# A change to a kernel

A Trainium2 kernel in Tile for eight cores. Each change is traced through the code before it is run; then its result is given, and at the end why.

## The inputs

From the reference program:

~~~python
D_MODEL = 1024
BATCH = 1
SEQ = 512
DEPTH = 2
N_META = 16
BLOCK = 128
HEAD_DIM = 64
RWKV_WIDTH = D_MODEL // 2
FOX_WIDTH = D_MODEL - RWKV_WIDTH
RWKV_HEADS = RWKV_WIDTH // HEAD_DIM
FOX_HEADS = FOX_WIDTH // HEAD_DIM
D_FF = 2816
LORA_DECAY = 64
LORA_A = 64
LORA_V = 32
LORA_G = 160
NORM_EPS = 1e-6
LNX_EPS = 64e-5
NEG_INF = -1e30
N_RWKV_COLS = 3 * RWKV_WIDTH + LORA_DECAY + LORA_A + LORA_G
N_FOX_COLS = 3 * FOX_WIDTH + FOX_HEADS
N_COLS = N_RWKV_COLS + N_FOX_COLS
kernel_name = 'hybrid_rwkv7_fox_macaron_trunk'
_drawn_inputs = setup_float32
def setup_float32(seed: int = 0) -> dict:
    key = jax.random.key(0)
    ks = jax.random.split(key, 24)
    f32 = jnp.float32
    def nrm(k, shape, scale):
        return jax.random.normal(k, shape, f32) * scale
    def unif(k, shape, lo, hi):
        return jax.random.uniform(k, shape, f32, lo, hi)
    dm1 = DEPTH - 1
    return {
        'x': nrm(ks[0], (BATCH, SEQ, D_MODEL), 1.0),
        'meta_tokens': nrm(ks[1], (N_META, D_MODEL), 1.0),
        'norm_gains': 1.0 + nrm(ks[2], (DEPTH, 6, D_MODEL), 0.02),
        'ffn_w_in': nrm(ks[3], (DEPTH, 2, D_MODEL, 2 * D_FF), D_MODEL ** -0.5),
        'ffn_w_out': nrm(ks[4], (DEPTH, 2, D_FF, D_MODEL), D_FF ** -0.5),
        'w_in': nrm(ks[5], (DEPTH, D_MODEL, N_COLS), D_MODEL ** -0.5),
        'w_in_vres': nrm(ks[6], (dm1, D_MODEL, LORA_V), D_MODEL ** -0.5),
        'shift_mu': unif(ks[7], (DEPTH, N_RWKV_COLS), 0.0, 1.0),
        'shift_mu_vres': unif(ks[8], (dm1, LORA_V), 0.0, 1.0),
        'decay_up': nrm(ks[9], (DEPTH, LORA_DECAY, RWKV_WIDTH), 0.1),
        'decay_bias': unif(ks[10], (DEPTH, RWKV_WIDTH), -6.0, -1.0),
        'iclr_up': nrm(ks[11], (DEPTH, LORA_A, RWKV_WIDTH), 0.5 * LORA_A ** -0.5),
        'iclr_bias': nrm(ks[12], (DEPTH, RWKV_WIDTH), 0.1),
        'gate_up': nrm(ks[13], (DEPTH, LORA_G, RWKV_WIDTH), LORA_G ** -0.5),
        'vres_up': nrm(ks[14], (dm1, LORA_V, RWKV_WIDTH), 0.5 * LORA_V ** -0.5),
        'vres_bias': 1.0 + nrm(ks[15], (dm1, RWKV_WIDTH), 0.1),
        'k_k': 0.85 + nrm(ks[16], (DEPTH, RWKV_WIDTH), 0.02),
        'k_a': 1.0 + nrm(ks[17], (DEPTH, RWKV_WIDTH), 0.02),
        'r_k': nrm(ks[18], (DEPTH, RWKV_HEADS, HEAD_DIM), 0.1),
        'ln_x_w': 1.0 + nrm(ks[19], (DEPTH, RWKV_WIDTH), 0.02),
        'ln_x_b': nrm(ks[20], (DEPTH, RWKV_WIDTH), 0.02),
        'forget_bias': unif(ks[21], (DEPTH, FOX_HEADS), 1.0, 6.0),
        'fox_out_gain': 1.0 + nrm(ks[22], (DEPTH, FOX_WIDTH), 0.02),
        'w_out': nrm(ks[23], (DEPTH, D_MODEL, D_MODEL), D_MODEL ** -0.5),
    }
def setup_float32(seed=0):
    import zlib
    import numpy as np
    out = dict(_drawn_inputs(seed))
    spreads = {}
    factors = {'shift_mu_vres': 29.776,
     'iclr_bias': 3.054,
     'vres_bias': 142.48,
     'k_k': 29.22,
     'k_a': 5.579,
     'ln_x_w': 27.061,
     'ln_x_b': 59.755,
     'fox_out_gain': 12.986,
     'w_in_vres': 8.0,
     'vres_up': 8.0}
    for name, (base, spread) in spreads.items():
        noise = np.random.default_rng([zlib.crc32(name.encode()), seed]).standard_normal(out[name].shape)
        drawn = base * np.exp(spread * noise) if base else spread * noise
        out[name] = __import__('jax').numpy.asarray(drawn.astype(out[name].dtype))
    for name, factor in factors.items():
        out[name] = (out[name] * factor).astype(out[name].dtype)
    return out
def setup_inputs():
    return {k: jnp.asarray(v).astype(jnp.bfloat16) for k, v in setup_float32(0).items()}
~~~

## The kernel

This version passes the check below. Parts that the changes do not touch are left out, as marked.

~~~python
import math
import numpy as np
import ml_dtypes
import concourse.bass as bass
import concourse.tile as tile
from concourse import mybir
BF = mybir.dt.bfloat16
F16 = mybir.dt.float16
F32 = mybir.dt.float32
I32 = mybir.dt.int32
AF = mybir.ActivationFunctionType
OP = mybir.AluOpType
AX = mybir.AxisListType
GROUPS = [list(range(8))]
NG = 2
TG = 264
TC = 33
C = 88
NCH = 3
NEG = -1e30
EXH = math.exp(-0.5)
def input_shard_spec():
# ... lines 23 to 40 left out
def _constants():
    P = 128
# ... lines 43 to 67 left out
    cols = [ident, mean, blk, cen, lnw, epsw, np.tile(strict, (1, 3)), np.tile(incl, (1, 3)), np.tile(low, (1, 3)), neg, rst]
    return np.concatenate(cols, axis=1).astype(ml_dtypes.bfloat16)
ET = mybir.EngineType
class Lazy:
    def __init__(self, make, tile):
        self.make, self.tile = make, tile
    def __getitem__(self, i):
        return Lazy(lambda: self.make()[i], self.tile)
    def rearrange(self, *a, **k):
        return Lazy(lambda: self.make().rearrange(*a, **k), self.tile)
    def unsqueeze(self, *a):
        return Lazy(lambda: self.make().unsqueeze(*a), self.tile)
    def to_broadcast(self, *a):
        return Lazy(lambda: self.make().to_broadcast(*a), self.tile)
class Buf:
    def __init__(self, base=()):
        self.writers, self.readers, self.users, self.real, self.base = [], [], [], None, base
        self.owner = self.bank = None
class Op:
    def __init__(self, eng, stream, prio, call):
        self.eng, self.stream, self.prio, self.call = eng, stream, prio, call
        self.deps, self.after, self.end, self.extra, self.rate = set(), [], None, 0.0, None
        self.where, self.psum = (eng,), False
class Plan:
    SYNC = 0.19
    SLACK = 0.05
    LEAD = 6.0
    TAX = {("copy", "DVE"): 0.08, ("tensor_copy", "DVE"): 0.08, ("tensor_tensor", "POOL"): 0.4}
    WARM = 3500
    WARM_FROM = 8.0
    idle = None
    filled = 0
    CAP = {"main": 4, "side": 2}
    def __init__(self):
        self.ops, self.tags, self.stream, self.prio = [], {}, None, 1
        self.cols, self.banked, self.lines, self.engines = {}, [], {}, {}
    def tile(self, pool, bufs, shape, dt, name, tag):
        b = Buf()
        chain = self.tags.setdefault(tag, [])
        chain.append((b, bufs))
        def make():
            if b.real is None:
                b.real = pool.tile(shape, dt, name=name, tag=tag)
            return b.real
        return Lazy(make, (b,))
    def psum(self, pool, dt, name):
        b = Buf()
        b.owner = self.stream
        def make():
            if b.real is None:
                b.real = pool.tile([128, 512 if dt == F32 else 1024], dt, name=name, tag=f"bank{b.bank}")
            return b.real
        self.banked.append(b)
        if name in ("pg", "pu", "pd", "ps", "ptp", "pof"):
            self.lines.setdefault((b.owner, name[:2] in ("pg", "pu", "pd")), []).append(b)
        return Lazy(make, (b,))
    def fixed(self, tile):
        return Lazy(lambda: tile, (Buf(),))
    def record(self, eng, fn, reads, writes):
        op = Op(eng, self.stream, self.prio, fn)
        for b in reads:
            op.deps.update(b.writers)
            b.readers.append(op)
            for c in (b, *b.base):
                c.users.append(op)
        op.wb = list(writes)
        for b in writes:
            op.deps.update(b.readers)
            for o in reversed(b.writers):
                if o.eng == eng:
                    op.deps.add(o)
                    break
            op.deps.discard(op)
            b.writers.append(op)
            for c in (b, *b.base):
                c.users.append(op)
        self.ops.append(op)
        op.what = op.name = getattr(fn, 'what', '')
        return op
    NAMES = {("DVE", "copy"): "tensor_copy", ("ACT", "tensor_copy"): "copy"}
    def engine(self, eng, obj):
        plan = self
        if eng != "FLEX":
            self.engines[eng] = obj
        class Proxy:
            def __getattr__(self, name):
                def call(*args, **kw):
                    ap = [("out", kw["out"])] if "out" in kw else [("", args[0])]
                    outs_ = [ap[0][1]] + ([kw["accum_out"]] if "accum_out" in kw else [])
                    reads = {t for v in (*args, *kw.values()) if isinstance(v, Lazy) and not any(v is w for w in outs_) for t in v.tile}
                    real = lambda v: v.make() if isinstance(v, Lazy) else v
                    def issue():
                        fn = getattr(plan.engines[op.eng], plan.NAMES.get((op.eng, name), name))
                        a = [real(v) for v in args]
                        k = {n: real(v) for n, v in kw.items()}
                        o = k["out"] if "out" in k else a[0]
                        w = 1
                        for d in o.shape[1:]:
                            w *= d
                        if name == "tensor_reduce":
                            w = 1
                            for d in k["in_"].shape[1:]:
                                w *= d
                        aps = [v for v in (*a, *k.values()) if isinstance(v, bass.AP) and v.shape[1:] != [1] and len(v.shape) > 1 and v.shape[1] > 1]
                        small = not op.psum and all(v.dtype in (BF, F16) for v in aps)
                        if op.eng == "DVE":
                            op.rate = 0.00208 if "scan" in name else 0.00104 if not small or name == "scalar_tensor_tensor" else 0.00052 if name == "tensor_tensor" else 0.00026
                        return fn(*a, **k), w
                    issue.what = name
                    psum = any(isinstance(v, Lazy) and t.owner for v in (*args, *kw.values()) if isinstance(v, Lazy) for t in v.tile)
                    where = (eng,)
                    if name in ("copy", "tensor_copy"):
                        where = ("ACT", "DVE")
                    elif eng == "FLEX":
                        where = ("DVE", "POOL")
                    op = plan.record(where[0], issue, reads, {t for v in outs_ if isinstance(v, Lazy) for t in v.tile})
                    op.where, op.psum = where, psum
                    return op
                return call
        return Proxy()
    def cost(self, op, w, start, count=True):
        if op.eng == "PE":
            k = int(start // 3.413)
            full = self.cols.get(k - 1, 0) >= 3060
            hot = full and self.cols.get(k - 2, 0) >= 3060
            c = max(0.03, w * (0.512 if hot else 0.42 if full else 0.833) / 1000)
            if count:
                self.cols[k] = self.cols.get(k, 0) + w
            return c
        if op.eng == "ACT":
            return 0.07 + w * 0.00093
        if op.eng == "DVE":
            return 0.07 + w * (op.rate or 0.00104)
        if op.eng == "POOL" and w:
            return 0.1 + w * 0.0019
        return 0.1
    def issue(self, ready):
# ... lines 205 to 218 left out
        after = {id(o): [] for o in self.ops}
# ... lines 220 to 252 left out
        left = {id(o): len(o.deps) for o in self.ops}
        heads = []
        def add(o):
            at = {}
            for e in o.where:
                t = ready.get(id(o), 0.0)
                for d in o.deps:
                    lat = d.extra + (0.0 if d.eng == e == "PE" else 0.06 if d.eng == e else self.SYNC)
                    t = max(t, d.end + lat)
                at[e] = t
            heads.append((at, o))
# ... lines 264 to 266 left out
        while heads:
            starts = []
            at = min((t for t in bank_at if t is not None), default=None)
            for n, (at_, o) in enumerate(heads):
                b = opens.get(id(o))
                if b is not None and (at is None or held.get(b.owner, 0) >= self.CAP[b.owner[0]]):
                    continue
                best = None
                for e, t in at_.items():
# ... lines 276 to 278 left out
                    if best is None or t + self.TAX.get((o.what, e), 0.0) < best[0]:
                        best = (t + self.TAX.get((o.what, e), 0.0), t, e)
                starts.append((best[1], n, best[2]))
            assert starts, "the recorded programs wait for each other"
            t1, n1, eng = min(starts)
            near = [(tail[id(heads[n][1])] - (t - t1), -order[id(heads[n][1])], t, n) for t, n, e in starts if e == eng and t <= t1 + self.SLACK]
            _, _, t0, n = max(near)
            o = heads.pop(n)[1]
            o.eng = eng
            b = opens.get(id(o))
            if b is not None:
                b.bank = min((k for k in range(7) if bank_at[k] is not None), key=lambda k: (bank_at[k] > t0, -bank_at[k] if bank_at[k] <= t0 else bank_at[k]))
                bank_at[b.bank] = None
                held[b.owner] = held.get(b.owner, 0) + 1
            self.now = t0
            if o.eng == "PE":
                while self.idle is not None:
                    at_ = free.get("PE", 0.0)
                    span = self.cost(o, 256, at_, False)
                    recent = [r for r in recent if r[0] > at_ - 3.413]
                    if at_ + span > t0 or at_ < self.WARM_FROM or sum(r[1] for r in recent) >= self.WARM:
                        break
                    self.idle()
                    self.cost(o, 256, at_)
                    recent.append((at_, 256))
                    free["PE"] = at_ + span
                    self.filled += 1
                recent.append((t0, 0))
            inst, w = o.call()
            o.t = t0; o.wname = ','.join(str(getattr(getattr(b,'real',None),'name','?')) for b in o.wb) if hasattr(o,'wb') else ''; o.inst = getattr(getattr(inst, 'ins', None), 'name', None)
            globals()['LAST'] = self
            if o.eng == "PE":
                recent[-1] = (t0, w)
            o.end = t0 + self.cost(o, w, t0)
            free[o.eng] = o.end
            for b in closes.get(id(o), ()):
                pending[id(b)] -= 1
                if not pending[id(b)]:
                    bank_at[b.bank] = max(u.end for u in b.users) + self.SYNC
                    held[b.owner] -= 1
            for fn in o.after:
                fn(inst)
            for n in after[id(o)]:
                left[id(n)] -= 1
                if not left[id(n)]:
                    add(n)
def kernel(tc, ins, outs):
    nc = tc.nc
    out = outs[0]
    from contextlib import ExitStack
    with ExitStack() as es:
        _body(nc, tc, ins, out, es)
def _body(nc, tc, ins, out, es):
    const = es.enter_context(tc.sbuf_pool(name="const", bufs=1))
    wp = es.enter_context(tc.sbuf_pool(name="weights", bufs=1))
    wf = es.enter_context(tc.sbuf_pool(name="ffnw", bufs=2))
    io = es.enter_context(tc.sbuf_pool(name="io", bufs=1))
    wk_ = es.enter_context(tc.sbuf_pool(name="work", bufs=1))
    w2p = es.enter_context(tc.sbuf_pool(name="work2", bufs=2))
    ps = es.enter_context(tc.psum_pool(name="ps", bufs=1))
    nc.scalar.preload_act_table_set("natural_log_exp_and_others")
    pid = nc.sync.partition_id()
    plan = Plan()
    T, A_, V = plan.engine("PE", nc.tensor), plan.engine("ACT", nc.scalar), plan.engine("DVE", nc.vector)
    G = plan.engine("FLEX", nc.vector)
    plan.engines["POOL"] = nc.gpsimd
    act = A_.activation
    def bank(name, _, dt=F32):
        return plan.psum(ps, dt, name)
    class Work:
        def __init__(self, pool, bufs):
            self.pool, self.bufs = pool, bufs
        def tile(self, shape, dt, name, tag=None):
            g_ = plan.stream[-1]
            return plan.tile(self.pool, self.bufs, shape, dt, name, f"{tag or name}_{g_}")
    wk, w1p, wk2 = Work(wk_, 1), Work(wk_, 1), Work(w2p, 2)
    FFB = ((0, 1, 2, 3), (4, 5, 6, 7))
    FB = ((0, 1), (4, 5))
    SBS = ((2, 3), (6, 7))
# ... lines 358 to 363 left out
    selten = nc.inline_tensor(sel_np.astype(ml_dtypes.bfloat16), name="ksel")
    x, meta = ins["x"], ins["meta_tokens"]
    xt = [wk_.tile([TC, 1024], BF, name=f"xt{g}", tag=("snd_0", "act_1")[g]) for g in range(NG)]
    mt = wk_.tile([TC, 1024], BF, name="mt", tag="snd_1")
    sel = io.tile([TC, 2 * TC], BF, name="sel")
    cst = const.tile([128, cdat.shape[1]], BF, name="cst")
    nc.vector.memset(mt[:], 0.0)
    prev = nc.sync.snap((pid + 7) % 8)
    nc.sync.dma_start(out=xt[0][16:33, :], in_=x[0, bass.ds(pid * 33, 17), :])
    nc.sync.dma_start(out=xt[0][0:16, :], in_=x[0, bass.ds(prev * 33 + 17, 16), :])
    nc.scalar.dma_start(out=mt[0:16, :], in_=meta[:, :])
    nc.sync.dma_start(out=sel[:], in_=selten[bass.ds(pid, 1), :, :].rearrange("o p f -> (o p) f"))
    nc.scalar.dma_start(out=cst[:, 0:256], in_=cten[:, 0:256])
    gr = io.tile([96, 128], BF, name="gr")
    nc.scalar.dma_start(out=gr[:], in_=ins["norm_gains"][:, :, :].rearrange("l i (m p) -> (l i m) p", p=128))
    nc.sync.dma_start(out=xt[1][:], in_=x[0, bass.ds(pid * 33 + 248, 33), :])
    o = 0
    def take(n):
        nonlocal o
        r = cst[:, o : o + n]
        o += n
        return r
# ... lines 386 to 396 left out
    identh_t = const.tile([128, 128], F16, name="identh")
    nc.vector.tensor_copy(out=identh_t[:], in_=ident)
    identh = identh_t[:]
    BC = const.tile([128, 8], F32, name="bc")
    bias_vals = [40.0, -0.5, 0.5 * math.log(65536.0), 1e-6]
    for n_, v in enumerate(bias_vals):
        nc.vector.memset(BC[:, n_ : n_ + 1], v)
    B40, BMH, BLH, BE6 = (BC[:, n_ : n_ + 1] for n_ in range(4))
    WI = [[wf.tile([128, 8, 704], BF, name=f"wi{l}{f}", tag="wi") for f in range(2)] for l in range(2)]
    WO = [[wf.tile([128, 3, 1024], BF, name=f"wo{l}{f}", tag="wo") for f in range(2)] for l in range(2)]
    WP = [wp.tile([128, 8, 768], BF, name=f"wpj{l}") for l in range(2)]
    WX = [wp.tile([128, 1024], BF, name=f"wx{l}") for l in range(2)]
    def order(inst, behind):
        tc.add_manual_dep(
            inst.ins, behind.ins.name, mybir.DependencyInfo(mybir.DependencyClass.Sync, mybir.DependencyReason.DATA), reason="order"
        )
    queue = []
    loads = []
    def tick(inst):
        while loads and plan.now >= loads[0][0]:
            queue.extend(loads.pop(0)[1]())
        if queue:
            order(queue.pop(0)(), inst)
    def ffn_loads(l, f, n=2):
        src, so = ins["ffn_w_in"], ins["ffn_w_out"]
        res = []
        for k in range(0, 8, n):
            for part in range(2):
                res.append(
                    lambda k=k, part=part: nc.sync.dma_start(
                        out=WI[l][f][:, k : k + n, part * 352 : (part + 1) * 352],
                        in_=src[l, f, k * 128 : (k + n) * 128, bass.ds(pid * 352 + part * 2816, 352)].rearrange("(k p) n -> p k n", p=128),
                    )
                )
        for k in range(3):
            n_ = 128 if k < 2 else 96
            res.append(lambda k=k, n_=n_: nc.sync.dma_start(out=WO[l][f][0:n_, k, :], in_=so[l, f, k * 128 : k * 128 + n_, :]))
        return res
    def proj_loads(l):
        w = ins["w_in"]
        res = []
        def cols(dst, n, start):
            res.append(
                lambda: nc.sync.dma_start(
                    out=WP[l][:, :, dst : dst + n],
                    in_=w[l, :, start : start + n].rearrange("(k p) n -> p k n", p=128)
                    if isinstance(start, int)
                    else w[l, :, bass.ds(start, n)].rearrange("(k p) n -> p k n", p=128),
                )
            )
        cols(128, 64, pid * 64 + 1024)
        cols(192, 64 + 64, 1536)
        cols(0, 64, pid * 64)
        cols(64, 64, pid * 64 + 512)
        cols(320, 32, 1664 + 128)
        if l == 1:
            res.append(
                lambda: nc.sync.dma_start(
                    out=WP[l][:, :, 352:384], in_=ins["w_in_vres"][0, :, :].rearrange("(k p) n -> p k n", p=128)
                )
            )
        cols(384, 128, 1664)
        cols(512, 64, pid * 64 + 1824)
        cols(576, 64, pid * 64 + 1824 + 512)
        cols(704, 64, pid * 64 + 1824 + 1024)
        cols(640, 1, pid + 1824 + 1536)
        res.append(lambda: nc.sync.dma_start(out=WX[l][0:64, :], in_=ins["w_out"][l, bass.ds(pid * 64, 64), :]))
        res.append(lambda: nc.sync.dma_start(out=WX[l][64:128, :], in_=ins["w_out"][l, bass.ds(pid * 64 + 512, 64), :]))
        return res
    first_loads = ffn_loads(0, 0)
    for d in first_loads[:-3]:
        d()
    hres = [plan.fixed(const.tile([128, 8, TC], F32, name=f"h{g}")) for g in range(NG)]
    evr = [io.tile([128, 8, 8, TC], F16, name=f"ev{g}") for g in range(NG)]
    rvr = [io.tile([128, 8, 8, TC], F16, name=f"rv{g}") for g in range(NG)]
    ev, rv = [plan.fixed(t) for t in evr], [plan.fixed(t) for t in rvr]
    STT = const.tile([128, 12, 128], BF, name="stt")
    ST = [[plan.fixed(STT)[:, l * 6 + c, :] for c in range(6)] for l in range(2)]
    AQ = [plan.fixed(io.tile([128, NCH, 2, C], BF, name=f"aq{g}")) for g in range(NG)]
    BK = [plan.fixed(io.tile([128, NCH, 2, C], BF, name=f"bk{g}")) for g in range(NG)]
    SAP = [plan.fixed(io.tile([C, NCH, 128], BF, name=f"sap{g}")) for g in range(NG)]
    VF = [plan.fixed(io.tile([128, TG], F16, name=f"vfx{g}")) for g in range(NG)]
    QT = [plan.fixed(io.tile([128, TG], F16, name=f"qt{g}")) for g in range(NG)]
    EL = [plan.fixed(io.tile([128, NCH, C + 1], F32, name=f"el{g}")) for g in range(NG)]
    KSQ = [plan.fixed(io.tile([128, TG], BF, name=f"ksq{g}")) for g in range(NG)]
    RKK = [plan.fixed(io.tile([128, TG], F16, name=f"rkk{g}")) for g in range(NG)]
    KTR = [io.tile([128, NG * TG], F16, name=f"kt{l}") for l in range(2)]
    VFTR = [io.tile([C, 6, 128], F16, name=f"vft{l}") for l in range(2)]
    NCUMR = [io.tile([1, NG * TG], F32, name=f"ncum{l}") for l in range(2)]
    VFIRST = [plan.fixed(io.tile([64, TG], F16, name=f"vfirst{g}")) for g in range(NG)]
    KT, VFT, NCUM = ([[plan.fixed(t[l]) for _ in range(NG)] for l in range(2)] for t in (KTR, VFTR, NCUMR))
    def upto(views, g):
        return Lazy(views[0].make, tuple(t for v in views[: g + 1] for t in v.tile))
    EPSV = const.tile([128, 1], F32, name="epsv")
    ZC = const.tile([128, 1], F16, name="zc")
    nc.vector.memset(ZC[:], 0.0)
    GT, GH = (plan.fixed(const.tile([128, 96], F32, name=n)) for n in ("gt", "gh"))
    def gain(l, i, half=False):
        b = (l * 6 + i) * 8
        return (GH if half else GT)[:, b : b + 8].unsqueeze(2).to_broadcast([128, 8, TC])
    VEC = io.tile([26, 128], BF, name="vec")
    LDT = const.tile([128, 2, 128], BF, name="ld")
    LD = [LDT[:, l, :] for l in range(2)]
    LIT = const.tile([128, 2, 128], BF, name="li")
    LI = [LIT[:, l, :] for l in range(2)]
    LG1T = const.tile([128, 2, 128], BF, name="lg1")
    LG1 = [LG1T[:, l, :] for l in range(2)]
    LG2T = const.tile([128, 2, 128], BF, name="lg2")
    LG2 = [LG2T[:, l, :] for l in range(2)]
    LV = const.tile([128, 128], BF, name="lv")
    VT = plan.fixed(const.tile([128, 26], F32, name="vt"))
    OMV = plan.fixed(const.tile([128, 26], F32, name="omv"))
    B40V = plan.fixed(const.tile([128, 26], F32, name="b40v"))
    NGV = plan.fixed(const.tile([128, 26], F32, name="ngv"))
    RKM = [plan.fixed(const.tile([128, 128], BF, name=f"rkm{l}")) for l in range(2)]
    def load_mixer_consts():
        for t in (VEC, LDT, LIT, LG1T, LG2T, LV):
            nc.gpsimd.memset(t[:], 0.0)
        mu = ins["shift_mu"]
        sy = ac = nc.sync
        few = nc.sync
        sy.dma_start(
            out=VEC[0:2, :].rearrange("l (s d) -> l s d", s=2),
            in_=mu[:, 0:1024].rearrange("l (s n) -> l s n", s=2)[:, :, bass.ds(pid * 64, 64)],
        )
        sy.dma_start(out=VEC[2:4, 0:64], in_=mu[:, bass.ds(pid * 64 + 1024, 64)])
        few.dma_start(out=VEC[2:4, 64:128], in_=mu[:, 1536:1600])
        few.dma_start(out=VEC[4:6, 0:64], in_=mu[:, 1600:1664])
        few.dma_start(out=VEC[4:6, 64:96], in_=mu[:, 1792:1824])
        sy.dma_start(out=VEC[5:6, 96:128], in_=ins["shift_mu_vres"][:, :])
        few.dma_start(out=VEC[6:8, :], in_=mu[:, 1664:1792])
        sy.dma_start(out=VEC[8:10, 0:64], in_=ins["decay_bias"][:, :])
        ac.dma_start(out=VEC[8:10, 64:128], in_=ins["decay_bias"][:, :])
        sy.dma_start(out=VEC[10:12, 64:128], in_=ins["iclr_bias"][:, :])
        ac.dma_start(out=VEC[12:14, 64:128], in_=ins["k_k"][:, :])
        sy.dma_start(out=VEC[14:16, 64:128], in_=ins["k_a"][:, :])
        ac.dma_start(out=VEC[16:18, 64:128], in_=ins["r_k"][:, 0, :])
        sy.dma_start(out=VEC[18:20, 0:64], in_=ins["ln_x_w"][:, :])
        ac.dma_start(out=VEC[18:20, 64:128], in_=ins["fox_out_gain"][:, :])
        sy.dma_start(out=VEC[20:22, 0:64], in_=ins["ln_x_b"][:, :])
        ac.dma_start(out=VEC[23:24, 0:64], in_=ins["vres_bias"][:, :])
        sy.dma_start(out=VEC[24:26, 0:1], in_=ins["forget_bias"][:, :])
        both = lambda k, a, b: ins[k][:, a:b, :].rearrange("l p n -> p l n")
        sy.dma_start(out=LDT[64:128, :, 0:64], in_=both("decay_up", 0, 64))
        sy.dma_start(out=LDT[64:128, :, 64:128], in_=both("decay_up", 0, 64))
        sy.dma_start(out=LIT[0:64, :, 64:128], in_=both("iclr_up", 0, 64))
        sy.dma_start(out=LG1T[:, :, 0:64], in_=both("gate_up", 0, 128))
        sy.dma_start(out=LG2T[64:96, :, 0:64], in_=both("gate_up", 128, 160))
        ac.dma_start(out=LV[96:128, 0:64], in_=ins["vres_up"][0, :, :])
        nc.sync.dma_start(out=cst[:, 256:], in_=cten[:, 256:])
        for d in proj_now[:5]:
            d()
        queue.extend(proj_now[5:])
    for d in first_loads[-3:]:
        d()
    proj_now = proj_loads(0)
    load_mixer_consts()
    def state_memsets():
        def ms(t, v):
            nc.gpsimd.memset(t.make() if isinstance(t, Lazy) else t, v)
        for w_, a, b in ((0, 641, 704), (0, 352, 384), (1, 641, 704)):
            ms(WP[w_][:, :, a:b], 0.0)
        ms(EPSV[0:64, :], 64e-5)
        ms(EPSV[64:128, :], 0.0)
        ms(STT[:], 0.0)
        for l in range(2):
            ms(KTR[l][64:128, :], 0.0)
            ms(RKM[l][:], 1.0)
        for g in range(NG):
            ms(AQ[g][:], 0.0)
            ms(BK[g][:], 0.0)
            ms(SAP[g][:], 0.0)
            ms(VF[g][:], 1.0)
            ms(QT[g][:], 0.0)
            ms(QT[g][64:65, :], 1.0)
            ms(QT[g][96:97, :], 1.0)
            ms(EL[g][:, :, 0:1], 1.0)
            ms(KSQ[g][0:64, :], 0.0)
            ms(RKK[g][0:64, :], 0.0)
    def derive_vectors(behind):
        pv = bank("pv", None, BF)
        T.transpose(pv[:, 0:26], VEC[:], ident[0:26, 0:26]).deps.add(behind)
        V.tensor_copy(out=VT[:], in_=pv[:, 0:26])
        V.tensor_scalar(out=OMV[:], in0=VT[:], scalar1=-1.0, scalar2=1.0, op0=OP.mult, op1=OP.add)
        V.tensor_scalar(out=B40V[:], in0=VT[:], scalar1=40.0, scalar2=None, op0=OP.add)
        V.tensor_scalar(out=NGV[:], in0=VT[:], scalar1=-1.0, scalar2=None, op0=OP.mult)
        for l in range(2):
            V.tensor_scalar(out=RKM[l][:], in0=RKM[l][:], scalar1=VT[:, 16 + l : 17 + l], scalar2=None, op0=OP.mult)
    n_coll = 26
    cc = es.enter_context(
        tc.collective(replica_groups=GROUPS, shared_outs=[t[:] for t in evr] + [t[:] for t in rvr], sems=n_coll)
    )
    sems = list(cc.sems)
    def all_gather(g, u):
        def send():
            dst, s = evr[g], sems.pop(0)
            inc = cc.remote_dma_broadcast_einops(
                dst[:].rearrange("p r m j -> p r (m j)"), u[:].make().rearrange("p m j -> p (m j)"), remote_sem=s, repeat="R p f -> S p R f"
            )
            cc.wait_inc(s, inc, acquire=[dst[:]])
            return None, 0
        plan.record("POOL", send, u.tile, ev[g].tile).extra = 3.6
        return ev[g]
    def all_to_all(g, snd):
        def send():
            dst, s = rvr[g], sems.pop(0)
            inc = cc.remote_dma_broadcast_einops(
                dst[:].rearrange("p r m j -> p r (m j)"), snd[:].make().rearrange("p s m j -> p s (m j)"), remote_sem=s, rearrange="R p S f -> S p R f"
            )
            cc.wait_inc(s, inc, acquire=[dst[:]])
            return None, 0
        op = plan.record("POOL", send, snd.tile, rv[g].tile)
        op.extra = 4.1
        RV[g] = rv[g]
        return op
    def sig_tail(r, out_, last_bias=None):
        act(out=r, in_=r, func=AF.Exp, scale=-1.0, bias=B40[0:64])
        act(out=r, in_=r, func=AF.Ln, bias=1.0)
        act(out=out_, in_=r, func=AF.Exp, scale=-1.0)
    def rstd_of(g, t, name):
        sq = wk.tile([128, 8, TC], BF, name="sq")
        act(out=sq[:], in_=t, func=AF.Square)
        p = bank("pn", FB[g])
        for m in range(8):
            T.matmul(p[:, 0:TC], lhsT=meanw, rhs=sq[:, m, :], start=(m == 0), stop=(m == 7))
        r = wk.tile([128, TC], F32, name=name)
        act(out=r[:], in_=p[:, 0:TC], func=AF.Ln, bias=BE6)
        act(out=r[:], in_=r[:], func=AF.Exp, scale=-0.5)
        return r[:].unsqueeze(1).to_broadcast([128, 8, TC])
    def normed(g, src, l, i):
        hg = wk.tile([128, 8, TC], F32, name="hg", tag="lw")
        G.tensor_tensor(out=hg[:], in0=src, in1=gain(l, i), op=OP.mult)
        r = rstd_of(g, src, "r2")
        u = wk.tile([128, 8, TC], F16, name="u")
        last = V.tensor_tensor(out=u[:], in0=hg[:], in1=r, op=OP.mult)
        return u, last
    U, RV = {}, {}
    def post(g, l, i, half, nxt):
        p = bank("py", FB[g])
        rr = RV[g][:].rearrange("p r m j -> p r (m j)")
        for r_ in range(8):
            T.matmul(p[:, 0:TG], lhsT=identh, rhs=rr[:, r_, :], start=(r_ == 0), stop=(r_ == 7))
        y = p[:, 0:TG].rearrange("p (m j) -> p m j", j=TC)
        yg = wk.tile([128, 8, TC], F32, name="yg", tag="eN")
        r = rstd_of(g, y, "r1")
        V.tensor_tensor(out=yg[:], in0=y, in1=gain(l, i, half), op=OP.mult)
        yield 2.0
        V.tensor_tensor(out=yg[:], in0=yg[:], in1=r, op=OP.mult)
        V.tensor_tensor(out=hres[g][:], in0=hres[g][:], in1=yg[:], op=OP.add)
        if nxt is None:
            return
        u, _ = normed(g, hres[g][:], *nxt)
        U[g] = all_gather(g, u)
        yield 4.0
    def down(g, nk, lhs_of, rhs_of):
        snd = wk.tile([128, 8, 8, TC], F16, name="snd")
        for m in range(8):
            p = bank("pd", FFB[g])
            for k in range(nk):
                mm = T.matmul(p[:, 0:TG], lhsT=lhs_of(k, m), rhs=rhs_of(k), start=(k == 0), stop=(k == nk - 1))
            src = p[:, 0:TG].rearrange("p (s j) -> p s j", j=TC)
            if m % 2:
                V.tensor_copy(out=snd[:, :, m, :], in_=src)
                if m < 7:
                    yield 1.0
            else:
                A_.copy(out=snd[:, :, m, :], in_=src)
        sent.append(all_to_all(g, snd))
        yield 3.5
    sent = []
    def ffn(g, l, f):
        W, u = WI[l][f], U[g]
        av = wk.tile([128, 3, TG], F16, name="act")
        for t in range(3):
            n = 128 if t < 2 else 96
            pg = bank("pg", FFB[g])
            pu = bank("pu", FFB[g])
            for p, off in ((pg, 0), (pu, 352)):
                for k in range(8):
                    mm = T.matmul(
                        p[0:n, 0:TG], lhsT=W[:, k, off + t * 128 : off + t * 128 + n], rhs=u[:, :, k, :], start=(k == 0), stop=(k == 7)
                    )
                mm.after.append(tick)
            rl = wk.tile([128, TG], F32, name="rl", tag=("wr", "Lc")[t % 2])
            sg = wk.tile([128, TG], F32, name="sg", tag=("rn", "ar")[t % 2])
# ... lines 682 to 691 left out
    YB = {}
    H, Lo = slice(64, 128), slice(0, 64)
    def mixer(g, l):
# ... lines 695 to 700 left out
        def proj(t):
            p = bank("pp", FB[g] if t < 3 else SBS[g])
            for k in range(8):
                mm = T.matmul(p[:, 0:TG], lhsT=W[:, k, t * 128 : (t + 1) * 128], rhs=u[:, :, k, :], start=(k == 0), stop=(k == 7))
            mm.after.append(tick)
            return p
        def shifted(t, dst):
            p = proj(t)
            b = wk.tile([128, TG + 1], F16, name=f"yb{t}")
            act(out=b[:, 0:1], in_=ZC[:] if g == 0 else YB[l, t][:, TG : TG + 1], func=AF.Copy)
            YB[l, t] = b
            act(out=b[:, 1 : TG + 1], in_=p[:, 0:TG], func=AF.Copy, scale=v_(t))
            V.scalar_tensor_tensor(out=dst, in0=p[:, 0:TG], scalar=om(t), in1=b[:, 0:TG], op0=OP.mult, op1=OP.add)
        vw = wk.tile([128, TG], F16, name="vw")
        rk = wk.tile([128, TG], F16, name="rk")
        ag = wk.tile([128, 2, TG], F16, name="ag")
# ... lines 717 to 721 left out
        w1 = w1p.tile([128, TG], F16, name="w1")
        wr = w1p.tile([128, TG], F32, name="wr")
# ... lines 724 to 730 left out
        lw = w1p.tile([128, TG], F32, name="lw")
# ... lines 732 to 735 left out
        Lc = w1p.tile([128, TG], F32, name="Lc")
# ... lines 737 to 740 left out
        eN = w1p.tile([128, TG], F32, name="eN")
# ... lines 742 to 747 left out
        rn = w1p.tile([128, TG], F32, name="rn")
# ... lines 749 to 751 left out
        kk = w1p.tile([128, TG], F16, name="kk")
# ... lines 753 to 755 left out
        ar = w1p.tile([128, TG], F32, name="ar")
        ta = w1p.tile([128, TG], F16, name="ta")
# ... lines 758 to 761 left out
        km = w1p.tile([128, TG], F16, name="km")
        V.tensor_scalar(out=km[H], in0=ta[H], scalar1=v_(7)[H], scalar2=om(7)[H], op0=OP.mult, op1=OP.add)
        kp = w1p.tile([128, TG], F16, name="kp")
        G.tensor_tensor(out=kp[H], in0=rk[H], in1=km[H], op=OP.mult)
        b2 = w1p.tile([128, TG], F16, name="b2")
# ... lines 767 to 776 left out
        else:
            pvv = bank("pvv", FB[g])
            T.matmul(pvv[:, 0:TG], lhsT=LV[:], rhs=a2, start=True, stop=True)
            vr = w1p.tile([64, TG], F32, name="vr", tag="wr")
            tv = w1p.tile([64, TG], F16, name="tv")
            act(out=vr[:], in_=pvv[Lo, 0:TG], func=AF.Relu, bias=b40(11)[Lo])
            sig_tail(vr[:], tv[:])
            dv = w1p.tile([64, TG], F16, name="dv")
            V.tensor_tensor(out=dv[:], in0=VFIRST[g][:], in1=vw[Lo], op=OP.subtract)
            V.tensor_tensor(out=dv[:], in0=tv[:], in1=dv[:], op=OP.mult)
            vv = wk.tile([64, TG], F16, name="vv")
# ... lines 788 to 791 left out
        def side():
            shifted(3, ag[:, 1, :])
            gs_ = wk.tile([128, 2, TG], F16, name="gs")
            gf = w1p.tile([128, 2, TG], F32, name="gf")
# ... lines 796 to 803 left out
            gate = wk.tile([64, TG], F16, name="gate")
# ... lines 805 to 810 left out
            bon = wk.tile([64, TG], F16, name="bon")
# ... lines 812 to 824 left out
            fa = w1p.tile([1, TG], F32, name="fa", tag="gf")
            fb = w1p.tile([1, TG], F32, name="fb")
# ... lines 827 to 846 left out
            ofx = w1p.tile([128, TG], F32, name="ofx")
            box["ofx"] = ofx
            for c in range(NCH):
# ... lines 850 to 853 left out
                mx = wk2.tile([C, 4], F32, name="mx")
# ... lines 855 to 863 left out
                nm = wk2.tile([C, 1], F32, name="nm")
# ... lines 865 to 868 left out
                pr = wk2.tile([C, 6 * C], F16, name="pr")
# ... lines 870 to 875 left out
                prt = wk.tile([C, 6 * C], F16, name="prt")
# ... lines 877 to 885 left out
        plan.stream, plan.prio = ("side", g), 3
        for _ in side():
            pass
        plan.stream, plan.prio = held
        def cc3(name, lf_, rf_, n):
            p = bank(name, FB[g])
            for c in range(NCH):
                T.matmul(p[0:C, c * n : (c + 1) * n], lhsT=lf_(c), rhs=rf_(c), start=True, stop=True)
            return p
        def masked(p, mask, name):
            t = wk.tile([C, NCH, C], F16, name=name)
            V.tensor_tensor(out=t[:].rearrange("p c t -> p (c t)"), in0=p[0:C, 0:TG], in1=mask, op=OP.mult)
            return t
        flat = lambda t: t[:].rearrange("p c t -> p (c t)")
        At, Qt, Bt, Kt = (lambda c: aq[:, c, 0, :]), (lambda c: aq[:, c, 1, :]), (lambda c: bk[:, c, 0, :]), (lambda c: bk[:, c, 1, :])
        PT = masked(cc3("p1", Bt, At, C), m_strict, "AabT")
        P = masked(cc3("p2", At, Bt, C), m_low, "Aab")
        def toks(src, name):
            p = bank(name, FB[g], BF)
            for c in range(NCH):
                T.transpose(p[0:C, c * 128 : (c + 1) * 128], src(c), ident)
            return p
        f3 = lambda a: a.rearrange("p (c f) -> p c f", f=128)
        def dbl(j, P, PT, TT):
            Pn = w1p.tile([C, NCH, C], BF, name=f"P{j % 2}")
            PTn = None
            if j < 6:
                PTn = w1p.tile([C, NCH, C], BF, name=f"PT{j % 2}")
# ... lines 914 to 919 left out
            TTn = w1p.tile([C, NCH, C], BF, name=f"TT{j % 2 + 1}")
            V.tensor_tensor(out=flat(TTn), in0=pt_[0:C, 0:TG], in1=flat(TT), op=OP.add)
            return Pn, PTn, TTn
        TT = w1p.tile([C, NCH, C], BF, name="TT0")
        V.tensor_tensor(out=TT[:], in0=PT[:], in1=ident[0:C, 0:C].unsqueeze(1).to_broadcast([C, NCH, C]), op=OP.add)
        P, PT, TT = dbl(1, P, PT, TT)
        yield 1.2
        P, PT, TT = dbl(2, P, PT, TT)
        yield 1.2
        AakT = masked(cc3("p3", Kt, At, C), m_strict, "AakT")
        BT0 = wk.tile([C, NCH, 128], BF, name="BT0")
        A_.copy(out=BT0[:], in_=f3(toks(Bt, "t0")[0:C, 0:384]))
        P, PT, TT = dbl(3, P, PT, TT)
        yield 1.2
        UR = w1p.tile([C, NCH, 128], BF, name="UR")
# ... lines 935 to 937 left out
        P, PT, TT = dbl(4, P, PT, TT)
        yield 1.2
        BT1 = wk.tile([C, NCH, 128], BF, name="BT1")
        A_.copy(out=BT1[:], in_=f3(toks(Kt, "t1")[0:C, 0:384]))
        P, PT, TT = dbl(5, P, PT, TT)
        yield 1.2
        AqbT = masked(cc3("p4", Bt, Qt, C), m_incl, "AqbT")
        P, PT, TT = dbl(6, P, PT, TT)
# ... lines 946 to 948 left out
        UW = w1p.tile([C, NCH, 128], BF, name="UW")
# ... lines 950 to 953 left out
        UT = w1p.tile([128, NCH, C], BF, name="UT")
# ... lines 955 to 959 left out
        MT = w1p.tile([128, NCH, 128], BF, name="MT")
        V.tensor_tensor(out=MT[:], in0=f3(pm[:, 0:384]), in1=ident.unsqueeze(1).to_broadcast([128, NCH, 128]), op=OP.add)
        for c in range(NCH):
            ci = g * NCH + c
            if ci < 5:
# ... lines 965 to 970 left out
                )
        yield 1.0
        psa = bank("psa", FB[g])
        for c in range(NCH):
# ... lines 975 to 986 left out
        osq = wk.tile([128, TG], BF, name="osq")
        fsq = wk.tile([128, TG], BF, name="fsq")
# ... lines 989 to 993 left out
        rsd = w1p.tile([128, TG], F32, name="rsd", tag="lw")
        act(out=rsd[:], in_=pvr[:, 0:TG], func=AF.Ln, bias=EPSV[:])
        act(out=rsd[:], in_=rsd[:], func=AF.Exp, scale=-0.5)
        oc = wk.tile([128, TG], F16, name="oc")
        on = w1p.tile([64, TG], F16, name="on")
        V.scalar_tensor_tensor(out=on[:], in0=por[Lo, 0:TG], scalar=v_(9)[Lo], in1=rsd[Lo], op0=OP.mult, op1=OP.mult)
        V.tensor_tensor(out=on[:], in0=on[:], in1=bon[:], op=OP.add)
        V.tensor_tensor(out=oc[Lo], in0=on[:], in1=gate[:], op=OP.mult)
        V.scalar_tensor_tensor(out=oc[H], in0=ofx[H], scalar=v_(9)[H], in1=rsd[H], op0=OP.mult, op1=OP.mult)
        yield 3.0
        yield from down(g, 1, lambda k, m: WX[l][:, m * 128 : (m + 1) * 128], lambda k: oc[:])
    ready = {}
    def start(g):
        p = bank("px0", FB[g])
        for m in range(8):
            o_ = p[:, m * TC : (m + 1) * TC]
            w_ = slice(m * 128, (m + 1) * 128)
            op = T.matmul(o_, lhsT=xt[g][:, w_], rhs=ident[0:TC, 0:TC] if g else sel[:, 0:TC], start=True, stop=bool(g))
            ready[id(op)] = 5.2 if g else 4.4
            if g == 0:
                T.matmul(o_, lhsT=mt[:, w_], rhs=sel[:, TC : 2 * TC], start=False, stop=True)
        if g == 0:
            pt = bank("pt", FB[g], BF)
            T.transpose(pt[:, 0:96], gr[:], ident[0:96, 0:96])
            V.tensor_copy(out=GT[:], in_=pt[:, 0:96])
        V.tensor_copy(out=hres[g][:], in_=p[:, 0:TG].rearrange("p (m j) -> p m j", j=TC))
        u, last = normed(g, hres[g][:], 0, 0)
        U[g] = all_gather(g, u)
        if g == 0:
            V.tensor_scalar(out=GH[:], in0=GT[:], scalar1=0.5, scalar2=None, op0=OP.mult)
        else:
            plan.ops[-1].after.append(lambda _: state_memsets())
    def finish(g):
        hb = wk.tile([128, 8, TC], F16, name="hb", tag="u")
        V.tensor_copy(out=hb[:], in_=hres[g][:])
        e = all_gather(g, hb)
        ecs = []
        for m in range(8):
            t = wk.tile([128, TG], F16, name=f"ec{m}", tag=["vw", "rk", "osq", "oc", "yb0", "yb1", "yb2", "yb3"][m])
            (V.tensor_copy if m % 2 else A_.copy)(out=t[:, 0:TG].rearrange("p (r j) -> p r j", j=TC), in_=e[:, :, m, :])
            ecs.append(t)
        for c in range(NCH):
            p = bank("pfin", FFB[g], F16)
            of_ = wk.tile([C, 1024], BF, name="ofin", tag=("snd", "act", "gf")[c])
            for m in range(8):
                T.transpose(p[0:C, m * 128 : (m + 1) * 128], ecs[m][:, c * C : (c + 1) * C], identh)
            V.tensor_copy(out=of_[:, 0:512], in_=p[0:C, 0:512])
            A_.copy(out=of_[:, 512:1024], in_=p[0:C, 512:1024])
            def store(of_=of_, t0=g * TG + c * C - 16):
                lo = max(0, -t0)
                return nc.sync.dma_start(out=out[0, t0 + lo : t0 + C, :], in_=of_[lo:C, :].make()), 0
            plan.record("SP", store, of_.tile, ())
    def program(g):
        plan.stream = ("main", g)
        def run(prio, gen):
            plan.prio = prio
            for _ in gen:
                pass
        start(g)
        for l in range(2):
            run(2, ffn(g, l, 0))
            if g == 0 and l == 0:
                derive_vectors(sent[0])
            run(0, post(g, l, 1, True, (l, 2)))
            run(1, mixer(g, l))
            run(0, post(g, l, 3, False, (l, 4)))
            run(2, ffn(g, l, 1))
            run(0, post(g, l, 5, True, (1, 0) if l == 0 else None))
        plan.prio = 0
        finish(g)
    loads.extend([(24.0, lambda: ffn_loads(0, 1)), (45.0, lambda: ffn_loads(1, 0) + proj_loads(1)), (95.0, lambda: ffn_loads(1, 1))])
    for g in range(NG):
        program(g)
    es.enter_context(tc.manual_schedule(engines={ET.PE, ET.Activation, ET.DVE, ET.Pool}))
    spare = ps.tile([128, 512], F32, name="spare", tag="bank7")
    plan.idle = lambda: nc.tensor.matmul(spare[:, 0:256], lhsT=ident, rhs=cst[:, 0:256], start=True, stop=True)
    plan.issue(ready)
    assert not loads and not queue
~~~

## The check

Each version is built for the chip and then run in the instruction-level simulator with its race detector on. The run must end, and the outputs must be finite and agree with the reference within bounds. A version can fail by a data race, a semaphore race, a deadlock, NaN or inf, wrong values, a read of memory that it has not written, or a refusal by the build. The simulator fills memory that was never written with NaN and refuses most reads of bytes that still belong to an earlier tile. Tile gives a tile its slot at its first write; tiles of one tag take their slots in the order in which the code first writes them, while other ready work may be reordered; a deadlock over slots is found when the kernel is built.

## Change 1, to the kernel above

~~~diff
--- before.py
+++ after.py
@@ -405,7 +405,8 @@
     WI = [[wf.tile([128, 8, 704], BF, name=f"wi{l}{f}", tag="wi") for f in range(2)] for l in range(2)]
     WO = [[wf.tile([128, 3, 1024], BF, name=f"wo{l}{f}", tag="wo") for f in range(2)] for l in range(2)]
     WP = [wp.tile([128, 8, 768], BF, name=f"wpj{l}") for l in range(2)]
-    WX = [wp.tile([128, 1024], BF, name=f"wx{l}") for l in range(2)]
+    wo_ = es.enter_context(tc.sbuf_pool(name="mixw", bufs=1))
+    WX = [wo_.tile([128, 8, 1024], BF, name=f"wx{l}", tag="wx") for l in range(2)]
     def order(inst, behind):
         tc.add_manual_dep(
             inst.ins, behind.ins.name, mybir.DependencyInfo(mybir.DependencyClass.Sync, mybir.DependencyReason.DATA), reason="order"
@@ -460,8 +461,17 @@
         cols(576, 64, pid * 64 + 1824 + 512)
         cols(704, 64, pid * 64 + 1824 + 1024)
         cols(640, 1, pid + 1824 + 1536)
-        res.append(lambda: nc.sync.dma_start(out=WX[l][0:64, :], in_=ins["w_out"][l, bass.ds(pid * 64, 64), :]))
-        res.append(lambda: nc.sync.dma_start(out=WX[l][64:128, :], in_=ins["w_out"][l, bass.ds(pid * 64 + 512, 64), :]))
+        return res
+    def out_loads(l):
+        res = []
+        for h_ in range(2):
+            src = ins["w_out"][l, h_ * 512 : (h_ + 1) * 512, :].rearrange("(r p) n -> p r n", p=64)
+            for r in range(0, 8, 2):
+                res.append(
+                    lambda h_=h_, r=r, src=src: nc.sync.dma_start(
+                        out=WX[l][h_ * 64 : (h_ + 1) * 64, r : r + 2, :], in_=src[:, r : r + 2, :]
+                    )
+                )
         return res
     first_loads = ffn_loads(0, 0)
     for d in first_loads[:-3]:
@@ -469,7 +479,8 @@
     hres = [plan.fixed(const.tile([128, 8, TC], F32, name=f"h{g}")) for g in range(NG)]
     evr = [io.tile([128, 8, 8, TC], F16, name=f"ev{g}") for g in range(NG)]
     rvr = [io.tile([128, 8, 8, TC], F16, name=f"rv{g}") for g in range(NG)]
-    ev, rv = [plan.fixed(t) for t in evr], [plan.fixed(t) for t in rvr]
+    ovr = [io.tile([128, 8, TC], F16, name=f"ov{g}") for g in range(NG)]
+    ev, rv, ov = ([plan.fixed(t) for t in ts] for ts in (evr, rvr, ovr))
     STT = const.tile([128, 12, 128], BF, name="stt")
     ST = [[plan.fixed(STT)[:, l * 6 + c, :] for c in range(6)] for l in range(2)]
     AQ = [plan.fixed(io.tile([128, NCH, 2, C], BF, name=f"aq{g}")) for g in range(NG)]
@@ -584,7 +595,7 @@
             V.tensor_scalar(out=RKM[l][:], in0=RKM[l][:], scalar1=VT[:, 16 + l : 17 + l], scalar2=None, op0=OP.mult)
     n_coll = 26
     cc = es.enter_context(
-        tc.collective(replica_groups=GROUPS, shared_outs=[t[:] for t in evr] + [t[:] for t in rvr], sems=n_coll)
+        tc.collective(replica_groups=GROUPS, shared_outs=[t[:] for t in evr + rvr + ovr], sems=n_coll)
     )
     sems = list(cc.sems)
     def all_gather(g, u):
@@ -609,6 +620,15 @@
         op.extra = 4.1
         RV[g] = rv[g]
         return op
+    def swap_heads(g, oc):
+        def send():
+            dst, s = ovr[g], sems.pop(0)
+            inc = cc.remote_dma_broadcast_einops(
+                dst[:], oc[:].make().rearrange("p (s j) -> p s j", j=TC), remote_sem=s, rearrange="R p S f -> S p R f"
+            )
+            cc.wait_inc(s, inc, acquire=[dst[:]])
+            return None, 0
+        plan.record("POOL", send, oc.tile, ov[g].tile).extra = 3.0
     def sig_tail(r, out_, last_bias=None):
         act(out=r, in_=r, func=AF.Exp, scale=-1.0, bias=B40[0:64])
         act(out=r, in_=r, func=AF.Ln, bias=1.0)
@@ -633,9 +653,16 @@
     U, RV = {}, {}
     def post(g, l, i, half, nxt):
         p = bank("py", FB[g])
-        rr = RV[g][:].rearrange("p r m j -> p r (m j)")
-        for r_ in range(8):
-            T.matmul(p[:, 0:TG], lhsT=identh, rhs=rr[:, r_, :], start=(r_ == 0), stop=(r_ == 7))
+        if i == 3:
+            for m in range(8):
+                for r_ in range(8):
+                    T.matmul(
+                        p[:, m * TC : (m + 1) * TC], lhsT=WX[l][:, r_, m * 128 : (m + 1) * 128], rhs=ov[g][:, r_, :], start=(r_ == 0), stop=(r_ == 7)
+                    )
+        else:
+            rr = RV[g][:].rearrange("p r m j -> p r (m j)")
+            for r_ in range(8):
+                T.matmul(p[:, 0:TG], lhsT=identh, rhs=rr[:, r_, :], start=(r_ == 0), stop=(r_ == 7))
         y = p[:, 0:TG].rearrange("p (m j) -> p m j", j=TC)
         yg = wk.tile([128, 8, TC], F32, name="yg", tag="eN")
         r = rstd_of(g, y, "r1")
@@ -1001,7 +1028,7 @@
         V.tensor_tensor(out=oc[Lo], in0=on[:], in1=gate[:], op=OP.mult)
         V.scalar_tensor_tensor(out=oc[H], in0=ofx[H], scalar=v_(9)[H], in1=rsd[H], op0=OP.mult, op1=OP.mult)
         yield 3.0
-        yield from down(g, 1, lambda k, m: WX[l][:, m * 128 : (m + 1) * 128], lambda k: oc[:])
+        swap_heads(g, oc)
     ready = {}
     def start(g):
         p = bank("px0", FB[g])
@@ -1061,7 +1088,7 @@
             run(0, post(g, l, 5, True, (1, 0) if l == 0 else None))
         plan.prio = 0
         finish(g)
-    loads.extend([(24.0, lambda: ffn_loads(0, 1)), (45.0, lambda: ffn_loads(1, 0) + proj_loads(1)), (95.0, lambda: ffn_loads(1, 1))])
+    loads.extend([(24.0, lambda: out_loads(0) + ffn_loads(0, 1)), (60.0, lambda: ffn_loads(1, 0) + proj_loads(1)), (95.0, lambda: out_loads(1) + ffn_loads(1, 1))])
     for g in range(NG):
         program(g)
     es.enter_context(tc.manual_schedule(engines={ET.PE, ET.Activation, ET.DVE, ET.Pool}))
~~~

### Trace

1. Hunks in order.
 - `WX` moves to pool `mixw` (bufs=1, tag "wx"): two tiles of [128, 8, 1024] bf16 share one 16 KiB slot.
 - `proj_loads` loses its two `w_out` DMAs. New `out_loads(l)` returns 8 DMAs of two r-blocks each.
 - `ovr` is added: two [128, 8, 33] fp16 tiles, joined to `shared_outs`.
 - `swap_heads` is a Pool op that sends `oc`, pops one semaphore and has extra 3.0.
 - `post` with i == 3 runs 64 matmuls of 33 columns from `WX[l]` and `ov[g]` into bank `py`.
 - The mixer ends in `swap_heads` instead of `down`.
 - `loads` gains `out_loads(0)` at 24.0 and `out_loads(1)` at 95.0; the middle entry moves from 45.0 to 60.0.

2. Semaphores: is 26 still the count? Per group there is one gather in `start`, four FFN exchanges, two mixer exchanges, five gathers in `post` (the last has `nxt` None) and one in `finish`, so 13. Two groups make 26. `swap_heads` pops exactly where the mixer's `all_to_all` popped.

3. Layout of the swap. `oc` is [128, 264], viewed as p, s = 8, j = 33. The destination is S p R f, so core S holds `ov[p, R, j]`: rank R's 64 RWKV rows on partitions 0-63 and its 64 FoX rows on 64-127. `out_loads` puts `w_out[h*512 + r*64 + p]` at `WX[h*64 + p, r]`. These are the rows that core r formerly loaded with `pid * 64` and `pid * 64 + 512`. Contracting over partitions and r therefore gives the same sum.

4. Matmul legality. Stationary [128, 128] bf16, moving [128, 33] fp16, fp32 out; `down` used the same dtype pair. Output columns are m*33 to m*33+32, and 8 * 33 = 264 fp32 lies inside one bank. Could the `start=True` of m = 1 spoil m = 0? The Trainium skill's PSUM page says such a matmul clears has-written bits across the bank and not data. Each m finishes its eight r steps before the next m starts, so no open group is cut.

5. Can a peer overwrite `ovr[g]` in layer 1 while layer 0 is still being read? The layer 1 swap on any core follows gathers that every core sends after its own `post(g, 0, 3)` read `ov[g]`. `record` also places the send after local readers through `op.deps.update(b.readers)`. The data path closes this.

6. The single "wx" slot. `WX[1]` waits for the release of `WX[0]`, whose last reader is `post(1, 0, 3)`. DMAs that may sit behind it on SP are `ffn_loads(1, 1)` and stores, which no layer 0 post needs. No cycle follows from the printed lines. Growth is about 12 KiB plus 1 KiB per partition; the full total cannot be formed because widths are left out.

7. Who writes the weights before they are read? Queued DMAs are emitted only by `tick`, and one call pops one: `if queue: order(queue.pop(0)(), inst)`. The plan's `record` knows nothing of these DMAs, so no plan edge holds a matmul behind its weight load. The load must be emitted earlier than the matmul. Do enough ticks exist?

8. Tick supply. In `ffn` the `mm.after.append(tick)` stands inside `for p, off`, so 3 * 2 = 6 per group and 12 per FFN. In `proj` there is one per call; `WP` has 768 columns, hence six blocks, six ticks per group and 12 per mixer. `down` has no tick. Parts of `ffn`, `mixer` and `side` are left out; the printed lines show no other. In the printed lines the four FFNs and two mixers give 72 ticks, and 60 of them precede the last FFN.

9. Demand before the change. The initial queue is 12 - 5 = 7, then 11, then 11 + 13 = 24, then 11. The first gate group of `ffn(g, 1, 1)` reads all k for part 0, and k = 6 part 0 is the seventh DMA in `ffn_loads`. So 7 + 11 + 24 + 7 = 49 pops are needed, against 60 printed ticks. Up to 11 idle ticks are harmless there.

10. Demand after. The initial queue is 10 - 5 = 5, then 8 + 11 = 19, then 11 + 11 = 22, then 8 ahead of the last FFN's loads. By the same matmul 5 + 19 + 22 + 8 + 7 = 61 pops are needed. At most 60 ticks are printed, so unless an unprinted line holds a tick, the k = 6 load is not yet emitted even with no idle tick.

11. Idle ticks make it worse. Ticks 1 to 5 empty the initial queue. Those from tick 6 until planned time 24 pop nothing, because `plan.now >= loads[0][0]` is false. The first FFN begins near 12 us in the plan (4.4 start, norm, gather with extra 3.6), so several fall before 24.

12. Does it break earlier? Let n be the ticks of the first FFN at or after 24. The mixer adds 12 in the printed lines. The first gate group of `ffn(0, 0, 1)` needs eight `WX` loads plus seven `WI` loads, 15 pops, so with the printed ticks alone n must be at least 3. With n = 0 and the printed ticks alone, only four `WI[0][1]` pieces (k 0 to 3) are emitted and the k = 4 matmul reads columns never written. Whether n reaches 3 depends on times partly left out, but step 10's count of printed ticks holds for every n.

13. What happens to the late load? It is traced after its reader, so it can only be ordered behind that reader as a later write. The matmul does not wait. It meets bytes of `WI` with no write, or those of the tile that had the slot before. The first failing tile is partly written already (with n at least 3, at least two pieces of `WI[1][1]`), so it has a slot.

14. The closing `assert not loads and not queue` needs 65 pops in 72 printed ticks. Idle ticks before 24 number at most 7, and later FFNs plausibly fall after 60 and 95, so it probably holds; it is a lesser risk for a build refusal.

15. Weighing: layout, semaphores, PSUM flags and slot reuse close. The shortage of ticks does not; it is likely from 61 against 60 printed ticks, with a possible earlier instance in `ffn(0, 0, 1)`. The forecast is a read of FFN weights not yet loaded. What could undo it is a tick in an unprinted line.

Verdict before the run: it reads memory that it has not written, or goes out of bounds (chance of passing: 13 in 100).

### Result

The version was refused by the build.

~~~text
ValueError: Not enough space for pool "mixw" with 16 kb per partition, max_allocated=0 in MemoryType.SB. There was 6.40625 kb per partition left
Pool allocated at kernel.py:408
~~~

## Trying a fix

The build refuses pool `mixw`: it needs 16 KB per partition and 6.40625 KB was left. `WX` is now [128, 8, 1024] bf16, 8 * 1024 * 2 = 16 KB, in place of two 2 KB tiles, so 9.59375 KB is missing. The line that sets it off is the new `WX` tile; the one tag already folds both layers. A repair has to free that much and keep the full `w_out`. `WP` holds two 12 KB tiles, each used by one layer, so one slot frees 12 KB. Then the early Pool memset of `WP[1]` would wait for layer 0's projections, so its zero columns must come by a queued DMA. Step 10's tick shortage, 61 pops against 60 printed ticks, is still present on the printed lines; two pops per tick close it.

~~~diff
--- before.py
+++ after.py
@@ -405,5 +405,6 @@
     WI = [[wf.tile([128, 8, 704], BF, name=f"wi{l}{f}", tag="wi") for f in range(2)] for l in range(2)]
     WO = [[wf.tile([128, 3, 1024], BF, name=f"wo{l}{f}", tag="wo") for f in range(2)] for l in range(2)]
-    WP = [wp.tile([128, 8, 768], BF, name=f"wpj{l}") for l in range(2)]
+    WP = [wp.tile([128, 8, 768], BF, name=f"wpj{l}", tag="wpj") for l in range(2)]
+    zten = nc.inline_tensor(np.zeros((128, 8, 63), dtype=ml_dtypes.bfloat16), name="kzero")
     wo_ = es.enter_context(tc.sbuf_pool(name="mixw", bufs=1))
     WX = [wo_.tile([128, 8, 1024], BF, name=f"wx{l}", tag="wx") for l in range(2)]
@@ -417,5 +418,5 @@
         while loads and plan.now >= loads[0][0]:
             queue.extend(loads.pop(0)[1]())
-        if queue:
+        for _ in range(min(2, len(queue))):
             order(queue.pop(0)(), inst)
     def ffn_loads(l, f, n=2):
@@ -462,4 +463,6 @@
         cols(704, 64, pid * 64 + 1824 + 1024)
         cols(640, 1, pid + 1824 + 1536)
+        if l == 1:
+            res.append(lambda: nc.sync.dma_start(out=WP[l][:, :, 641:704], in_=zten[:, :, :]))
         return res
     def out_loads(l):
@@ -566,5 +569,5 @@
         def ms(t, v):
             nc.gpsimd.memset(t.make() if isinstance(t, Lazy) else t, v)
-        for w_, a, b in ((0, 641, 704), (0, 352, 384), (1, 641, 704)):
+        for w_, a, b in ((0, 641, 704), (0, 352, 384)):
             ms(WP[w_][:, :, a:b], 0.0)
         ms(EPSV[0:64, :], 64e-5)
~~~

Sharing the `WP` slot leaves 18.40625 KB for the 16 KB pool. The first write of `WP[1]` waits on SP for layer 0's projections, and nothing queued behind it serves them, so no slot cycle should arise. With the zero load, 62 pops must precede the first gate group of the last FFN; the 60 printed ticks now give up to 120. The risks are planned times 60.0 and 95.0 falling too late for their readers, and a hidden fault in the new exchange. Chance of passing: 62 in 100.

The patched version passed the check.

The run confirms that the freed 12 KB lets `mixw` fit and that the outputs agree; the patched version was not run on a chip. It cures the fault and gives up loading `WP[1]` while layer 0 still projects. "must come by a queued DMA" is false: one tile for both layers would keep its zeros in columns 641 to 703, which no weight load of either layer writes. "still present" and "each used by one layer" lean on unprinted lines. Two pops per tick were not tested alone.

## Why change 1 failed

The rule comes from the message: a pool needs its whole size free in SBUF when it is placed. The tag "wx" had already folded two layers into one slot, so that saving was spent. Before the change, `WX` held only one pair of 64-row blocks per core and layer instead of all eight r-blocks, and that let it fit. With two `ovr` tiles of 528 bytes, the net growth is 13344 bytes per partition.

On a chip. The build refuses this version, so no program exists and nothing reaches a chip.

The trace in hindsight. Step 6 stopped short at "the full total cannot be formed because widths are left out". That is true, and it had the growth right, but a lower bound was enough. Printed tiles, in bytes per partition, without `cst`: const 9478, `WP` 24576, `wf` 34816, io 40124 plus 1056 for `ovr`, and the two work pools about 90544 over both groups. That is about 200594. The Trainium skill's SBUF page gives about 208 KiB usable, so at most about 12,200 remain, below 16384 even before `cst` and any unprinted tile.

Steps 10 to 13 then built the forecast on tick counts. The refused version never ran, so that shortage was not put to a test. The patched version frees the space and doubles the pops per tick in one patch, so its pass neither shows nor excludes the shortage. Step 15 put it first without closing space, so the verdict named a read of unwritten memory in a version that the build refuses.

To carry over. When a change enlarges a tile or adds one, take the largest printed tile of each tag in bytes per partition, times bufs, and sum over all tags without `offset=` in the SBUF pools open at the same time as a lower bound against the usable SBUF. Unprinted widths only make it worse, so a bound that already fails settles the case before any ordering question.
